# A change to a kernel

A Trainium2 kernel in raw Bass. Each change is traced through the code before it is run; then its result is given, and at the end why.

## The inputs

From the reference program:

~~~python
D_MODEL = 1024
BATCH = 1
SEQ = 256
DEPTH = 2
DEC_BATCH = 8
DEC_SEQ = 8
PAST_LEN = 1024
PAGE_SIZE = 128
D_MIX = D_MODEL
D_A = D_MIX // 2
H_A = 4
DV_A = D_A // H_A
DQK_A = DV_A // 2
D_B = D_MIX - D_A
H_B = 4
DK_B = D_B // H_B
DV_B = D_B // H_B
CONV_W = 4
CHUNK = 64
Q_BLOCK = 128
D_FF = 2816
N_EXPERTS = 8
TOP_K = 2
D_FF_E = 2816
ALPHA = (2 * DEPTH) ** 0.25
BETA_INIT = (8 * DEPTH) ** -0.25
LN_EPS = 1e-5
N_DENSE = (DEPTH + 1) // 2
N_MOE = DEPTH // 2
A_Q = 2 * H_A * DQK_A
A_K = 2 * H_A * DQK_A
A_V = H_A * DV_A
B_QKV = 3 * D_B
B_BETA = H_B
B_DECAY = H_B
B_GATE = D_B
D_IN = A_Q + A_K + A_V + B_QKV + B_BETA + B_DECAY + B_GATE
SPLIT_IDX = (A_Q, A_Q + A_K, A_Q + A_K + A_V, A_Q + A_K + A_V + B_QKV,
             A_Q + A_K + A_V + B_QKV + B_BETA, A_Q + A_K + A_V + B_QKV + B_BETA + B_DECAY)
kernel_name = 'hymba_diffattn_gdn_deepnorm_adaln_step'
~~~

The reference program's inputs, by name, type and shape:

~~~text
x_prompt: float32 [1, 256, 1024]
x_sample: float32 [8, 8, 1024]
cache_k: float32 [2, 80, 128, 4, 128]
cache_v: float32 [2, 80, 128, 4, 128]
state_conv: float32 [2, 8, 3, 1536]
state_delta: float32 [2, 8, 4, 128, 128]
page_table: int32 [8, 8]
c_prompt: float32 [1, 1024]
c_sample: float32 [8, 1024]
w_in: float32 [2, 1024, 3592]
w_out: float32 [2, 1024, 1024]
lam_params: float32 [2, 4, 64]
subln_a: float32 [2, 128]
conv_w: float32 [2, 4, 1536]
a_log: float32 [2, 4]
dt_bias: float32 [2, 4]
norm_b: float32 [2, 128]
ada_w: float32 [2, 1024, 6144]
ada_b: float32 [2, 6144]
ln1_g: float32 [2, 1024]
ln1_b: float32 [2, 1024]
ln2_g: float32 [2, 1024]
ln2_b: float32 [2, 1024]
dense_w_up: float32 [1, 1024, 5632]
dense_w_down: float32 [1, 2816, 1024]
moe_router: float32 [1, 1024, 8]
moe_router_b: float32 [1, 8]
moe_w_up: float32 [1, 8, 1024, 5632]
moe_w_down: float32 [1, 8, 2816, 1024]
~~~

## The kernel

This version passes the check below. Parts that the changes do not touch are left out, as marked.

~~~python
from contextlib import ExitStack
import math
import numpy as np
import concourse.bass as bass
from concourse import mybir
ALU = mybir.AluOpType
ACT = mybir.ActivationFunctionType
AX = mybir.AxisListType
F32 = mybir.dt.float32
I32 = mybir.dt.int32
P = 128
D = 1024
KT = D // P
SEQ = 256
NSEQ = 8
DSEQ = 8
NS = NSEQ * DSEQ
# ... lines 18 to 21 left out
PAST = 1024
PAGE = 128
NPG = PAST // PAGE
NPOOL = 80
# ... lines 26 to 38 left out
RING = 6
CH = 256
# ... lines 41 to 55 left out
C_ID, C_TRI, C_TRIS, C_SAME, C_LEV = 0, 128, 256, 320, 384
C_SEQM = C_LEV + 7 * 128
# ... lines 58 to 64 left out
NC = C_QV + 8
NPAIR = NSEQ // 2
# ... lines 67 to 85 left out
def constant_tables():
# ... lines 87 to 113 left out
    ds = (np.arange(PAST)[None, :] - (PAST + rt[:, None])).astype(np.float32)
# ... lines 115 to 122 left out
class Chain:
    def __init__(self, eng, sem):
        self.eng, self.sem, self.n, self.extra, self.start = eng, sem, 0, 0, 0
    def __call__(self, ins):
        self.n += 1
        ins.then_inc(self.sem, 1)
        self.eng.wait_ge(self.sem, self.extra + self.n)
    def loop(self, reg, per):
        self.extra, self.start = reg * per, self.n
    def done(self, per, times):
        assert self.n - self.start == per, (self.n - self.start, per)
        self.extra, self.n = 0, self.start + per * times
def trunk_kernel(nc, x_p, x_s, cache_k, cache_v, st_conv, st_delta, ptab, c_p, c_s, w_in, w_out, lam_p,
# ... lines 136 to 138 left out
    with ExitStack() as ctx:
        def sb(name, shape, dt=F32):
            return ctx.enter_context(nc.sbuf_tensor(name, shape, dt))
        def sem(name):
            return ctx.enter_context(nc.semaphore(name))
# ... lines 144 to 154 left out
        xrow = big[:, 0:3 * D].rearrange("p (a n) -> p a n", a=3)
        yrow = xrow
        ring = sb("ring", [P, RING, KT * CH])
# ... lines 158 to 170 left out
        tail = piece(12 * 27).rearrange("p (f n) -> p f n", f=12)
# ... lines 172 to 174 left out
        C = sb("C", [P, NC])
# ... lines 176 to 200 left out
        vring = cut(8 * 512).rearrange("p (a n) -> p a n", a=8)
        kring = cut(4 * 512).rearrange("p (a n) -> p a n", a=4)
        ktb = cut(2 * 512).rearrange("p (a n) -> p a n", a=2)
        scb = cut(2 * (PAST + NS)).rearrange("p (a n) -> p a n", a=2)
        ptb = cut(9 * P).rearrange("p (a n) -> p a n", a=9)
# ... lines 206 to 212 left out
        Gb_e, bbs, DT, LT, QK, LM, X, XT, PP, rT, rr, vn, kd, qd, oG, sG = [g4() for _ in range(16)]
# ... lines 214 to 218 left out
        kdm = (DT, LT), (LM, X)
# ... lines 220 to 236 left out
        def c3(t, a):
            return t.rearrange("p (h t) -> p h t", h=H)[:, :, 0:a]
        s_tab = sem("tables_loaded")
        s_pt = sem("page_table_loaded")
        s_ones = sem("ones_written")
        s_full = [sem(f"chunk_loaded_{i}") for i in range(RING)]
# ... lines 243 to 251 left out
        s_mean = sem("ln_mean")
# ... lines 253 to 287 left out
        s_pO = sem("p_out")
        s_qbz = sem("q_blocks_zero")
        s_qb = sem("q_blocks")
        s_kf = [sem(f"k_page_{i}") for i in range(4)]
        s_vf = [sem(f"v_page_{i}") for i in range(8)]
        s_kt = sem("k_page_transposed")
        s_ktA = sem("k_page_copied_act")
        s_kmm = sem("k_page_scored")
        s_sS = sem("s_scores")
        s_sM = sem("s_max")
# ... lines 298 to 351 left out
        s_tab2 = sem("late_tables_loaded")
# ... lines 353 to 371 left out
        s_yT = sem("y_rows_psum")
        s_y = sem("y_rows")
        s_out = sem("outputs_stored")
        s_cd = sem("dve_chain")
        s_ca = sem("act_chain")
        s_cp = sem("pool_chain")
        block = ctx.enter_context(nc.Block())
        def full(pos, e=0):
            return s_full[pos % RING], 16 * (pos // RING + 1) + e * (16 * MLP_POS // RING)
        def chunk(pos):
            return ring[:, pos % RING, :].rearrange("p (k n) -> p k n", n=CH)
        def ada_pos(l, q, k):
            if q == 0:
                return k if l == 0 else POS_NEXT + k
            return POS_ADA[l] + KT * (q - 1) + k
        def ada_src(l, q, k):
            return ada_w[l][k * P:(k + 1) * P, ADA_W * q:ADA_W * (q + 1)]
        def mods(l, half=0, gate=False):
            return s_modev, 2 * (3 * l + (2 if half else 1 if gate else 0) + 1)
        def moe_full(p, i):
            n = POS_MLP[1] + p
            return s_full[n % RING], 16 * (n // RING + 1) + i * (16 * PAIR_POS // RING)
        def moe_slot(p, nk, W):
            return ring[:, (POS_MLP[1] + p) % RING, 0:nk * W].rearrange("p (k n) -> p k n", n=W)
# ... lines 396 to 407 left out
        def classes(eng, i):
            return [eng.value_load(cls[0:1, bass.ds(i + PAIRS * x, 1)], min_val=0, max_val=2) for x in range(2)]
        def wsrc(w, col):
            return w[:, bass.ds(col, CH)].rearrange("(k p) n -> p k n", p=P)
        N_TAB = [0, 0]
        def tables(sp):
# ... lines 414 to 423 stand in the diff
            ld(vrow[0:96, 1, :], conv_w.rearrange("l w (f p) -> (l w f) p", p=P))
            for n, v in enumerate((ln1_g, ln1_b, ln2_g, ln2_b)):
# ... lines 426 to 433 stand in the diff
            for l in range(DEPTH):
                ld_late(wba[:, l * KT:(l + 1) * KT, :], w_in[l][:, 3072:3080].rearrange("(k p) n -> p k n", p=P))
                ld_late(lamb[:, l, :], lam_p[l:l + 1].rearrange("o a b -> o (a b)").to_broadcast([P, 256]))
                ld_late(adt[:, 0, l, :], a_log[l:l + 1, :].to_broadcast([P, H]))
                ld_late(adt[:, 1, l, :], dt_bias[l:l + 1, :].to_broadcast([P, H]))
            ld_late(wr[:, 0:KT, :], m_r[0].rearrange("(k p) n -> p k n", p=P))
            ld_late(brb[:], m_rb[0:1, :].to_broadcast([P, NE]))
        N_TABLES, N_LATE = 16 * 13, 16 * 13
# ... lines 442 to 448 stand in the diff
                sp.dma_start(dst, src).then_inc(full(pos)[0], 16)
# ... lines 450 to 455 stand in the diff
                for j in range(UP):
                    for part in range(2):
                        p = pos + 2 * j + part
                        load(chunk(p), wsrc(w_up, part * FF + CH * j), p, e)
                for d in range(4):
                    for n, (f0, nf) in enumerate(DN_ROWS):
                        p = pos + 2 * UP + 3 * d + n
                        load(chunk(p)[:, 0:nf, :],
                             w_dn[f0 * P:(f0 + nf) * P, CH * d:CH * (d + 1)].rearrange("(k p) n -> p k n", p=P), p, e)
                for p in range(pos + MLP_CH, pos + MLP_POS):
                    sp.wait_ge(s_chunk, p - RING + 1 + e * MLP_POS)
                    sp.sem_inc(full(p)[0], 16)
            for l in range(DEPTH):
                if l > 0:
                    sp.wait_ge(s_chunk, POS_MLP[l - 1])
                sp.dma_start(rowb[0:24, :], st_conv[l].rearrange("s r n -> (s r) n")).then_inc(s_hist, 16)
# ... lines 472 to 475 left out
                for q in (1, 2):
                    for k in range(KT):
                        load_ada(l, q, k)
                def out_weights():
# ... lines 480 to 508 stand in the diff
                    with sp.Fori(0, PAIRS) as i:
                        ids = [sp.value_load(order[0:1, bass.ds(i + PAIRS * x, 1)], min_val=0, max_val=NE - 1) for x in range(2)]
                        ups = [mw_up[0, bass.ds(e, 1)].rearrange("o a b -> (o a) b") for e in ids]
                        dns = [mw_dn[0, bass.ds(e, 1)].rearrange("o a b -> (o a) b") for e in ids]
                        def slot(p, dst, src):
                            sp.wait_ge(s_chunk, POS_MLP[1] + p - RING + 1 + i * PAIR_POS)
                            sp.dma_start(dst, src.rearrange("(k p) n -> p k n", p=P)).then_inc(moe_full(p, i)[0], 16)
# ... lines 516 to 526 left out
                        for d0 in range(0, 12, 2):
                            for x in range(2):
                                for d in (d0, d0 + 1):
                                    f0, nf = (2 * d, 2) if d < 10 else (10 + d, 1)
                                    p = turn_of(x, 24 + d)
                                    slot(p, moe_slot(p, nf, D), dns[x][f0 * P:(f0 + nf) * P, :])
        @block.gpsimd
        def _(pool):
            link = Chain(pool, s_cp)
            nc.gpsimd.memset(onesm[:], 1.0).then_inc(s_ones, 1)
            nc.gpsimd.memset(mean1[:], 1.0 / D).then_inc(s_ones, 1)
            nc.gpsimd.memset(cols[:, 0:1], LN_EPS).then_inc(s_ones, 1)
            nc.gpsimd.memset(cols[:, 1:2], 1e-6).then_inc(s_ones, 1)
            nc.gpsimd.memset(cols[:, 2:3], -0.5 * math.log(P)).then_inc(s_ones, 1)
            nc.gpsimd.memset(cols[:, 3:4], 1.0).then_inc(s_ones, 1)
            nc.gpsimd.memset(small[:], 0.0).then_inc(s_ones, 1)
            nc.gpsimd.memset(siluC[:], 0.0).then_inc(s_ones, 1)
            nc.gpsimd.memset(wba[:, DEPTH * KT:, :], 0.0).then_inc(s_ones, 1)
            nc.gpsimd.memset(wr[:, KT:, :], 0.0).then_inc(s_ones, 1)
            pool.wait_ge(s_pt, 16)
            def store(dst, src):
                pool.dma_start(dst, src).then_inc(s_out, 16)
            for l in range(DEPTH):
# ... lines 550 to 553 left out
                def pages(s):
                    for p in range(NPG):
                        pg = pool.value_load(pt_sb[0:1, bass.ds(s * NPG + p, 1)], min_val=0, max_val=NPOOL - 1)
                        if p >= 4 or not isinstance(s, int) or s > 0 or l > 0:
                            pool.wait_ge(s_kt, 64 * l + s * NPG + p - 3)
                        pool.dma_start(kring[:, p % 4, :], cache_k[l, bass.ds(pg, 1)].rearrange("o k h d -> (o k) (h d)")
                                       ).then_inc(s_kf[p % 4], 16)
                pages(0)
                with pool.Fori(1, NSEQ) as s:
# ... lines 563 to 565 left out
                store(v_s[l].rearrange("s t h d -> (s t) (h d)"), va[0:NS, 2, :])
                pool.wait_ge(s_kst, l + 1)
                store(k_p[l, 0].rearrange("(a p) h d -> p a (h d)", p=P), kst[:, 0:2, :])
                store(k_s[l].rearrange("s t h d -> (s t) (h d)"), kst[0:NS, 2, :])
# ... lines 570 to 580 left out
            store(y_p[0].rearrange("(a p) n -> p a n", p=P), yrow[:, 0:2, :])
            store(y_s.rearrange("s t n -> (s t) n"), yrow[0:NS, 2, :])
            pool.wait_ge(s_out, 16 * 18)
# ... lines 584 to 594 stand in the diff
                    m = mm(ps[:, 1, 0:NTOK], mean1[:], sq[:, k, :], start=(k == 0), stop=(k == KT - 1))
                m.then_inc(s_var, 1)
            def take(pos, e=0):
                pe.wait_ge(*full(pos, e))
                return chunk(pos)
            def fill(n, b):
                for _ in range(n):
                    mm(ps[:, b, 0:P], onesm[:], mean1[:], start=True, stop=True)
            def two_tiles(w, b, rhs, n=NTOK, nk=KT, first=True, last=True):
                for o in range(2):
                    for k in range(nk):
                        m = mm(ps[:, b + o, 0:n], w[:, k, o * P:(o + 1) * P], rhs[:, k, 0:n],
                               start=(first and k == 0), stop=(last and k == nk - 1))
# ... lines 608 to 614 left out
            def narrow_rows(n, b):
                pe.wait_ge(s_narc, n + 1)
                for t, (c0, nt) in enumerate(TILES):
                    m = mm(ps[0:nt, b, 8 * t:8 * t + 8], lnv[:, c0:c0 + nt], C[:, C_GRP:C_GRP + 8], start=True, stop=True)
                return m
            def h_ready(m):
                fill(14, 3)
                pe.wait_ge(s_h, KT * (m + 1))
                pe.wait_ge(s_hs, m + 1)
            def up(pos, e, nff, rhs, n):
                for j in range(UP):
# ... lines 626 to 628 left out
                    w = take(pos + 2 * j, e)
                    two_tiles(w, b, rhs, n).then_inc(s_chunk, 1)
                    w = take(pos + 2 * j + 1, e)
                    two_tiles(w, b + 2, rhs, n).then_inc(s_chunk, 1)
                pe.wait_ge(s_ff, nff + UP)
            def dense():
                up(POS_MLP[0], 0, 0, hT, NTOK)
                for d in range(4):
                    for i, (f0, nf) in enumerate(DN_ROWS):
                        w = take(POS_MLP[0] + 2 * UP + 3 * d + i)
                        for o in range(2):
                            for k in range(nf):
# ... lines 641 to 646 stand in the diff
            def pack(ci, cj, i):
                N = places(ci, cj)[3]
                pe.wait_ge(s_prep, i + 1)
# ... lines 650 to 654 left out
            def big_slot(ci, j, i, h):
# ... lines 656 to 676 left out
                elif h == 1:
                    m.then_inc(s_chunk, 1 + 2 * q)
                elif q == 1:
# ... lines 680 to 773 left out
            def experts(ci, cj, i):
# ... lines 775 to 789 left out
                for d0 in range(0, 12, 2):
# ... lines 791 to 794 left out
                        turn_small(cj, 2, i)
                    for d in (d0, d0 + 1):
# ... lines 797 to 802 stand in the diff
                m = tr(ps[:, 0, b * P:b * P + n], vrow[0:n, b, :], ident[0:n, 0:n])
            m.then_inc(s_vecT, 1)
            for k in range(KT):
                if k >= 4:
                    pe.wait_ge(s_lnin, k - 3)
                for t, (c0, nt) in enumerate(TILES):
                    m = tr(ps[:, 1 + k % 4, c0:c0 + nt], xrow[0:nt, t, k * P:(k + 1) * P], ident[0:nt, 0:nt])
                m.then_inc(s_xt, 1)
            pe.wait_ge(s_silc, 1)
            def ada_rows(l, q, k, bank):
                pos = ada_pos(l, q, k)
                pe.wait_ge(*full(pos))
                for g in range(4):
                    m = mm(ps[32 * g:32 * g + 32, bank, :], siluC[:, k, :], ring[:, pos % RING, 512 * g:512 * (g + 1)],
# ... lines 817 to 825 left out
            for k in range(KT):
                ada_rows(0, 0, k, 6)
                if k == 1:
                    ln(0)
            ada_turn(0, 0, 5)
            for l in range(DEPTH):
                if l > 0:
                    ln(4 * l)
# ... lines 834 to 837 left out
                if l == 0:
                    pe.wait_ge(s_tab2, N_LATE)
# ... lines 840 to 920 left out
                def turn_key(i, n):
# ... lines 922 to 925 left out
                    for h in range(H):
                        m = tr(ps[:, n % 2, h * P:(h + 1) * P], kring[:, n % 4, h * P:(h + 1) * P], ident)
                    m.then_inc(s_kt, 1)
                def score_page(i, n):
                    g = NPAIR * l + i
                    a, p = n // NPG, n % NPG
                    if n == 0:
                        turn_key(i, 0)
                    if n + 1 < 2 * NPG:
                        turn_key(i, n + 1)
                    if n == 0:
                        pe.wait_ge(s_qb, g + 1)
                        if not (l == 0 and isinstance(i, int) and i == 0):
# ... lines 939 to 944 left out
                def score_new():
                    for a in range(2):
                        for h in range(H):
                            m = mm(ps[32 * h:32 * h + 32, 4, 0:NS], qbd[:, a, h, :], pA[:, 4 + h, SEQ:NTOK], start=(a == 0), stop=(a == 1))
                    m.then_inc(s_sS, 1)
                def turn_probs(i):
                    g = NPAIR * l + i
                    pe.wait_ge(s_sP, g + 1)
                    if isinstance(i, int) and i == 0:
                        pe.wait_ge(*mods(l, 1))
                    if not (l == 0 and isinstance(i, int) and i == 0):
                        pe.wait_ge(s_sO, g)
                    for p in range(NPG):
                        tr(ps[:, 5 + p // 4, (p % 4) * P:(p % 4 + 1) * P], scb[:, 0, p * P:(p + 1) * P], ident)
                    tr(ps[0:64, 4, P:2 * P], scb[:, 0, PAST:PAST + NS], ident).then_inc(s_sT, 1)
                def value_page(i, n):
                    g = NPAIR * l + i
                    a, p = n // NPG, n % NPG
                    if n == 0:
                        pe.wait_ge(s_sTc, g + 1)
# ... lines 965 to 972 stand in the diff
                            m = mm(out(h), ptb[0:NS, 8, 32 * h:32 * h + 32], va[0:NS, 2, h * P:(h + 1) * P], start=False, stop=True)
                        m.then_inc(s_sV, 1)
                def turn_out(i):
                    g = NPAIR * l + i
                    for a in range(2):
                        pe.wait_ge(s_ob, 2 * g + a + 1)
                        m = mm(ps[:, 6, 32 * a:32 * (a + 1)], ob[:, a, :], C[:, C_PAIR + 32 * a:C_PAIR + 32 * (a + 1)],
                               start=True, stop=True)
                    m.then_inc(s_oT, 1)
                def pair(i):
                    for n in range(LEAD):
                        score_page(i + 1, n)
                    turn_probs(i)
                    for n in range(LEAD, LEAD + 2):
                        score_page(i + 1, n)
                    for n in range(2 * NPG):
                        value_page(i, n)
                        if n + LEAD + 2 < 2 * NPG:
                            score_page(i + 1, n + LEAD + 2)
                            if n + LEAD + 2 == 2 * NPG - 1:
                                score_new()
                    turn_out(i)
                for n in range(2 * NPG):
                    score_page(0, n)
                score_new()
                pair(0)
                with pe.Fori(1, NPAIR - 1) as i:
                    pair(i)
                turn_probs(NPAIR - 1)
                for n in range(2 * NPG):
                    value_page(NPAIR - 1, n)
                turn_out(NPAIR - 1)
                def next_rows(ks):
                    if l == 0:
                        for k in ks:
# ... lines 1008 to 1082 left out
                def outputs(T):
# ... lines 1084 to 1089 left out
                    if smp:
# ... lines 1091 to 1101 left out
                        for h in range(H):
                            for b in range(2):
                                m = mm(ps[:, 6, h * P + 64 * b:h * P + 64 * b + 64], Rsb[:, 512 * b + h * P:512 * b + (h + 1) * P],
                                       C[:, C_KQ:C_KQ + 64], start=True, stop=True)
# ... lines 1106 to 1113 left out
                    fill(4 if smp or (l == 0 and T == 0) else 7, spare)
                    pe.wait_ge(s_gRc, n + 1)
                    for h in range(H):
                        m = tr(ps[0:nt, 2, h * P:(h + 1) * P], c3(rT, nt)[:, h, :], ident)
                    m.then_inc(s_gRt, 1)
                    fill(2, spare)
                    pe.wait_ge(s_gr, n + 1)
                    for h in range(H):
                        m = mm(ps[0:nt, 3, h * P:(h + 1) * P], c3(XT_, nt)[0:nt, h, :], c3(rr, P)[0:nt, h, :], start=True, stop=True)
                    m.then_inc(s_gV, 1)
                    fill(2, spare)
                    pe.wait_ge(s_gv, n + 1)
                    if not smp:
                        pe.wait_ge(s_gkd, n + 1)
                        for h in range(H):
                            m = mm(ps[:, 5, h * P:(h + 1) * P], c3(kd_, P)[0:nt, h, :], c3(vn, P)[0:nt, h, :], start=True, stop=True)
                        m.then_inc(s_gS, 1)
                    for h in range(H):
                        m = mm(ps[:, 4, h * P:h * P + nt], c3(vn, P)[0:nt, h, :], c3(QK_, nt)[0:nt, h, :], start=True, stop=smp)
                        if not smp:
                            m = mm(ps[:, 4, h * P:h * P + nt], Sp[:, h, :], c3(qd_, nt)[:, h, :], start=False, stop=True)
                    m.then_inc(s_gO, 1)
                    if smp:
                        for h in range(H):
                            pe.wait_ge(s_gkm, H * l + h + 1)
                            if h >= 2:
# ... lines 1140 to 1147 stand in the diff
                    pe.wait_ge(s_goq, n + 1)
                    mm(ps[:, 7, 0:H * nt], onesm[:], sG[:, 0:H * nt], start=True, stop=True).then_inc(s_gos, 1)
                prepare(0)
                next_rows((6, 7))
                fill(8 if l == 0 else 20, 6)
# ... lines 1153 to 1159 left out
                fill(14, 6)
# ... lines 1161 to 1165 left out
                fill(10, 0)
                pe.wait_ge(s_mB, 3 * (l + 1))
                pe.wait_ge(s_mA, H * (l + 1))
# ... lines 1169 to 1175 stand in the diff
                    dense()
                else:
                    narrow(wr, 7)
# ... lines 1179 to 1190 left out
                        m = mm(ps[:, 7, 24:32], onesm[0:nu, :], route[0:nu, 0, u, 0:NE], start=(u == 0), stop=(u == 2))
                    m.then_inc(s_pos, 1)
                    pe.wait_ge(s_hr, 4)
# ... lines 1194 to 1200 stand in the diff
                    m = tr(ps[0:nt, 2 * t + k // 4, (k % 4) * P:(k % 4 + 1) * P], xT[:, k, c0:c0 + nt], ident)
                m.then_inc(s_yT, 1)
        @block.scalar
        def _(act):
            A = nc.scalar.activation
            link = Chain(act, s_ca)
            def ln_exp_table():
                nc.scalar.preload_act_table_set("natural_log_exp_and_others")
            def ln_stats(n):
                for p in range(4):
                    act.wait_ge(s_xc, 4 * n + p + 1)
                    A(sq[:, 2 * p:2 * p + 2, :], xc[:, 2 * p:2 * p + 2, :], ACT.Square).then_inc(s_sq, 1)
                act.wait_ge(s_var, n + 1)
                link(A(lnv[:], ps[:, 1, 0:NTOK], ACT.Ln, bias=cols[:, 0:1]))
                A(rstd[:, 0, :], lnv[:], ACT.Exp, scale=-0.5).then_inc(s_rstd, 1)
            def ln_mod(n, l, half):
                if n > 0:
                    ln_stats(n)
                act.wait_ge(*mods(l, half))
                for k in range(KT):
                    act.wait_ge(s_xn, 4 * n + k // 2 + 1)
                    A(hT[:, k, 0:SEQ], xc[:, k, 0:SEQ], ACT.Identity, scale=mod[:, l, 24 * half + 8 + k, 0:1],
                      bias=mod[:, l, 24 * half + k, 0:1]).then_inc(s_h, 1)
            def ln_post(n, l, half):
                ln_stats(n)
                for k in range(KT):
                    act.wait_ge(s_xn, 4 * n + k // 2 + 1)
                    c = 32 * half + 8 * l + k
                    A(xT[:, k, :], xc[:, k, :], ACT.Identity, scale=vecT[:, 2, c:c + 1],
                      bias=vecT[:, 2, c + 16:c + 17]).then_inc(s_lnin, 1)
            def rinv(out, psum, scale, bias, last):
# ... lines 1232 to 1240 stand in the diff
            A(vecT[:, 0, 0:100], ps[:, 0, 0:100], ACT.Copy).then_inc(s_vec, 1)
            A(vecT[:, 1, 0:96], ps[:, 0, P:P + 96], ACT.Copy).then_inc(s_vec, 1)
# ... lines 1243 to 1245 left out
            ln_exp_table()
            def mod_rows(l, q, bank):
                act.wait_ge(s_chunk, ada_pos(l, q, KT - 1) + 1)
# ... lines 1249 to 1256 stand in the diff
                A(lamw[:, 2:4], lamw[:, 0:2], ACT.Exp).then_inc(s_lam, 1)
                if l == 0:
# ... lines 1259 to 1265 left out
                for c in range(N_WIN):
# ... lines 1267 to 1271 left out
                    elif c < 10:
# ... lines 1273 to 1275 left out
                        A(tail[:, f:f + 2, 0:3], pB[:, f:f + 2, SEQ:SEQ + 3], ACT.Copy)
                        A(tail[:, f:f + 2, 3:27].rearrange("p f (s r) -> p f s r", r=3), pBs[:, f:f + 2, :, 8:11], ACT.Copy
# ... lines 1278 to 1285 left out
                ln_exp_table()
# ... lines 1287 to 1325 left out
                def pair_q(i):
                    if l or not (isinstance(i, int) and i == 0):
                        act.wait_ge(s_sS, NPAIR * l + i)
                    for a in range(2):
                        for m_ in range(2):
                            r = slice(64 * m_, 64 * m_ + 64)
                            m = A(qbd[r, a, :, 16 * a + 8 * m_:16 * a + 8 * m_ + 8],
                                  pA[r, 0:H, bass.ds(SEQ + a * DSEQ + i * (2 * DSEQ), DSEQ)], ACT.Copy)
                    m.then_inc(s_qb, 1)
                def pair_k(i, ns):
                    g = NPAIR * l + i
                    for n in ns:
                        act.wait_ge(s_kt, 16 * g + n + 1)
                        if not (l == 0 and isinstance(i, int) and i == 0 and n < 2):
                            act.wait_ge(s_kmm, 16 * g + n - 1)
                        A(ktb[:, n % 2, :], ps[:, n % 2, :], ACT.Copy).then_inc(s_ktA, 1)
                def pair_exp(i):
                    act.wait_ge(s_sM, NPAIR * l + i + 1)
                    A(scb[:, 0, :], scb[:, 0, :], ACT.Exp, bias=small[:, 108:109], accum_out=small[:, 110:111]).then_inc(s_sE, 1)
                def probs_out(i):
                    g = NPAIR * l + i
                    act.wait_ge(s_sT, g + 1)
                    if l or not (isinstance(i, int) and i == 0):
                        act.wait_ge(s_sV, 2 * g)
                    A(ptb[:, 0:4, :], ps[:, 5, :].rearrange("p (a n) -> p a n", a=4), ACT.Copy).then_inc(s_sTc, 1)
                def rows_out(i, a):
                    act.wait_ge(s_sV, 2 * (NPAIR * l + i) + a + 1)
                    A(ob[:, a, :], ps[:, 7 - 2 * a, 0:P], ACT.Copy).then_inc(s_ob, 1)
                def turned_out(i):
# ... lines 1355 to 1378 stand in the diff
                turned_out(NPAIR - 1)
                act.wait_ge(s_sO, NPAIR * (l + 1))
# ... lines 1381 to 1392 left out
                def prepare(T):
# ... lines 1394 to 1399 left out
                    link(A(c3(Gb_, nt), c3(ps[:, 1, :], nt), ACT.Exp))
                    link(A(c3(DT_, nt)[0:nt], c3(DT_, nt)[0:nt], ACT.Exp))
# ... lines 1402 to 1404 left out
                    for h in range(H):
                        m = A(c3(kd_, P)[0:nt, h, :], ps[0:nt, 5, h * P:(h + 1) * P], ACT.Copy, scale=small[0:nt, 120 + h:121 + h])
                    m.then_inc(s_gkd, 1)
                def levels(tiles):
                    nt = TILES[tiles[0]][1]
                    for v in range(3 if tiles[0] == 2 else 7):
                        for x, T in enumerate(tiles):
                            i0 = 17 * l + (14 if T == 2 else 0) + len(tiles) * v + x
                            act.wait_ge(s_g1, i0 + 1)
                            A(c3(PREP[T][10], nt)[0:nt], c3(ps[0:nt, LEVEL_BANKS[T][0], :], nt), ACT.Copy).then_inc(s_g1c, 1)
                def outputs(T):
# ... lines 1416 to 1429 left out
                    A(vn[0:nt, :], ps[0:nt, 3, :], ACT.Copy).then_inc(s_gv, 1)
# ... lines 1431 to 1437 left out
                    A(sG[:, 0:H * nt].rearrange("p (h t) -> p h t", h=H), c3(oG, nt), ACT.Square).then_inc(s_goq, 1)
# ... lines 1439 to 1453 left out
                def silu(pos, e, n0, n, first):
                    for j in range(UP):
                        act.wait_ge(s_chunk, pos + 2 * j + 1 + e * MLP_POS)
# ... lines 1457 to 1541 left out
        def _(dve):
            V = nc.vector
            link = Chain(dve, s_cd)
            def ln(n):
                dve.wait_ge(s_mean, n + 1)
                for p in range(4):
                    V.tensor_tensor(xc[:, 2 * p:2 * p + 2, :], xT[:, 2 * p:2 * p + 2, :],
                                    ps[:, 0:1, 0:NTOK].to_broadcast([P, 2, NTOK]), ALU.subtract).then_inc(s_xc, 1)
                dve.wait_ge(s_rstd, n + 1)
                for p in range(4):
                    V.tensor_tensor(xc[:, 2 * p:2 * p + 2, :], xc[:, 2 * p:2 * p + 2, :],
                                    rstd[:, 0:1, :].to_broadcast([P, 2, NTOK]), ALU.mult).then_inc(s_xn, 1)
            def seqs(t):
                return t.rearrange("p k (s r) -> p k s r", r=DSEQ)
            def per_seq(l, f0, nf):
                m = mod[:, l, f0:f0 + nf, 1:9].rearrange("p k (s o) -> p k s o", o=1)
                return m.to_broadcast([P, nf, NSEQ, DSEQ])
            def ln_mod(n, l, half):
                if n > 0:
                    ln(n)
                dve.wait_ge(*mods(l, half))
                dve.wait_ge(s_xn, 4 * (n + 1))
                link(V.tensor_tensor(seqs(hT[:, :, SEQ:]), seqs(xc[:, :, SEQ:]), per_seq(l, 24 * half + 8, 8), ALU.mult))
                V.tensor_tensor(seqs(hT[:, :, SEQ:]), seqs(hT[:, :, SEQ:]), per_seq(l, 24 * half, 8), ALU.add).then_inc(s_hs, 1)
                V.tensor_scalar(xT[:], xT[:], ALPHA, None, ALU.mult).then_inc(s_xa, 1)
            def residual(src, k0, l, half):
                g0 = 24 * half + 16 + k0
                if k0 == 0:
                    dve.wait_ge(*mods(l, half, True))
                for o in range(2):
                    V.scalar_tensor_tensor(out=xT[:, k0 + o, 0:SEQ], in0=src[:, o, 0:SEQ], scalar=mod[:, l, g0 + o, 0:1],
                                           in1=xT[:, k0 + o, 0:SEQ], op0=ALU.mult, op1=ALU.add)
                t = seqs(ctmp[:, :, 0:NS])
                dve.wait_ge(s_lnin, KT * (4 * l + 2 * half + 1) + k0)
                link(V.tensor_tensor(t, seqs(src[:, :, SEQ:NTOK]), per_seq(l, g0, 2), ALU.mult))
                V.tensor_tensor(xT[:, k0:k0 + 2, SEQ:], xT[:, k0:k0 + 2, SEQ:], ctmp[:, :, 0:NS], ALU.add).then_inc(s_lnin, 2)
# ... lines 1578 to 1581 left out
            def mod_add(l, q, bank):
                dve.wait_ge(s_adT, 3 * l + q + 1)
                for h in range(2):
                    f = 16 * q + 8 * h
                    V.scalar_tensor_tensor(out=mod[:, l, f:f + 8, :], in0=ps[:, bank, 72 * h:72 * h + 72].rearrange("p (f j) -> p f j", j=9),
# ... lines 1587 to 1594 stand in the diff
                    m = V.tensor_reduce(lamw[:, a:a + 1], ctmp[:, 0, 0:64], AX.X, ALU.add)
                    if a == 0:
                        link(m)
# ... lines 1598 to 1601 left out
                link(V.scalar_tensor_tensor(out=lamc[:, l, 1:2], in0=C[:, C_ROW + 2:C_ROW + 3], scalar=lamc[:, l, 0:1],
                                            in1=C[:, C_ROW + 1:C_ROW + 2], op0=ALU.mult, op1=ALU.add))
# ... lines 1604 to 1630 left out
                V.tensor_copy(small[0:NS, 16:24], ps[0:NS, 7, 16:24]).then_inc(s_bae, 1)
# ... lines 1632 to 1650 left out
                V.tensor_copy(kst[0:NS, 2, :], ps[0:NS, 2, :]).then_inc(s_kst, 1)
# ... lines 1652 to 1694 left out
                def pair(i):
                    g = NPAIR * l + i
                    dve.wait_ge(s_sS, g + 1)
                    if l or not (isinstance(i, int) and i == 0):
                        dve.wait_ge(s_sT, g)
                    V.scalar_tensor_tensor(out=scb[:, 0, 0:PAST], in0=dS[:], scalar=C[:, C_ROW:C_ROW + 1],
                                           in1=ps[:, 2:4, :].rearrange("p a n -> p (a n)"), op0=ALU.mult, op1=ALU.add)
                    link(V.scalar_tensor_tensor(out=scb[:, 0, PAST:PAST + NS], in0=dN[:, bass.ds(i, 1), :].rearrange("p o n -> p (o n)"),
                                                scalar=C[:, C_ROW:C_ROW + 1], in1=ps[:, 4, 0:NS], op0=ALU.mult, op1=ALU.add))
                    V.tensor_reduce(small[:, 108:109], scb[:, 0, :], AX.X, ALU.max, negate=True).then_inc(s_sM, 1)
                    dve.wait_ge(s_sE, g + 1)
                    link(V.reciprocal(small[:, 110:111], small[:, 110:111]))
                    V.tensor_scalar(scb[:, 0, :], scb[:, 0, :], small[:, 110:111], lamc[:, l, 1:2], ALU.mult, ALU.mult).then_inc(s_sP, 1)
                    dve.wait_ge(s_sT, g + 1)
                    if l or not (isinstance(i, int) and i == 0):
                        dve.wait_ge(s_sV, 2 * g)
                    V.tensor_copy(ptb[0:64, 8, :], ps[0:64, 4, P:2 * P])
                    V.tensor_copy(ptb[:, 4:8, :], ps[:, 6, :].rearrange("p (a n) -> p a n", a=4)).then_inc(s_sTd, 1)
# ... lines 1713 to 1727 left out
                def level_mask(T, v):
                    nt = TILES[T][1]
                    lm = C[0:nt, C_LEV + v * P:C_LEV + v * P + nt].rearrange("p (o t) -> p o t", o=1).to_broadcast([nt, H, nt])
                    V.tensor_tensor(c3(PREP[T][8], nt)[0:nt], c3(PREP[T][7], nt)[0:nt], lm, ALU.mult).then_inc(s_lm, 1)
# ... lines 1732 to 1756 left out
                def levels(tiles):
                    nt = TILES[tiles[0]][1]
                    lev = 3 if tiles[0] == 2 else 7
                    for v in range(lev):
                        for x, T in enumerate(tiles):
                            i0 = 17 * l + (14 if T == 2 else 0) + len(tiles) * v + x
                            X_, XT_ = c3(PREP[T][9], nt)[0:nt], c3(PREP[T][3], nt)[0:nt]
# ... lines 1764 to 1767 left out
                            if v + 1 < lev:
                                V.tensor_tensor(X_, X_, c3(ps[0:nt, LEVEL_BANKS[T][1], :], nt), ALU.subtract)
                            V.tensor_tensor(XT_, XT_, c3(ps[0:nt, LEVEL_BANKS[T][2], :], nt), ALU.subtract).then_inc(s_g2c, 1)
                def right_side(T):
# ... lines 1772 to 1774 left out
                    if T == 2:
                        kS = ps[:, 6, :].rearrange("p (h b q n) -> p h b q n", h=H, b=2, q=2)[:, :, :, 0, :]
                        halves = lambda t: t.rearrange("p h (b n) -> p h b n", b=2)
                        link(V.tensor_tensor(halves(c3(rT, nt)), kS, halves(c3(Gb_, nt)), ALU.mult))
                    else:
                        link(V.tensor_tensor(c3(rT, nt), c3(ps[:, 1, :], nt), c3(Gb_, nt), ALU.mult))
                    link(V.tensor_tensor(c3(rT, nt), pB[:, 8:12, c0:c0 + nt], c3(rT, nt), ALU.subtract))
                    V.tensor_tensor(c3(rT, nt), c3(rT, nt), c3(bbs_, nt), ALU.mult).then_inc(s_gRc, 1)
                def prompt_state(T):
# ... lines 1784 to 1786 left out
                    for h in range(H):
                        m = V.scalar_tensor_tensor(out=Sp[:, h, :], in0=Sp[:, h, :], scalar=c3(PREP[T][0], nt)[:, h, nt - 1:nt],
                                                   in1=ps[:, 5, h * P:(h + 1) * P], op0=ALU.mult, op1=ALU.add)
                    m.then_inc(s_gSc, 1)
                def sample_states():
# ... lines 1792 to 1800 stand in the diff
                    dve.wait_ge(s_gkd, 3 * l + 3)
                    masked_keys(0)
                    masked_keys(1)
                    dve.wait_ge(s_gO, 3 * l + 3)
                    V.tensor_tensor(c3(oG, nt), c3(ps[:, 4, :], nt), c3(qd, nt), ALU.add).then_inc(s_goa, 1)
                    for h in range(H):
                        dve.wait_ge(s_gS, 6 * l + 3 + h)
                        for s in range(NSEQ):
                            V.scalar_tensor_tensor(out=Ss[:, s, h, :], in0=Ss[:, s, h, :], scalar=c3(Gb_e, nt)[:, h, 8 * s + 7:8 * s + 8],
# ... lines 1810 to 1813 left out
                def mix(T):
# ... lines 1815 to 1817 left out
                    link(V.tensor_tensor(c3(oG, nt), c3(oG, nt), g3, ALU.mult))
                    V.scalar_tensor_tensor(out=mixT[:, 4:8, c0:c0 + nt], in0=c3(oG, nt), scalar=vecT[:, 0, 98 + l:99 + l],
# ... lines 1820 to 1835 left out
                V.memset(kqp[:, :, NSEQ:NSEQ + 1, :], 0.0)
# ... lines 1837 to 1851 left out
                def swiglu(pos, e, n0, n, js):
                    for j in js:
                        dve.wait_ge(s_sil, n0 + j + 1)
                        dve.wait_ge(s_chunk, pos + 2 * j + 2 + e * MLP_POS)
# ... lines 1856 to 1917 left out
                def pair(i, final=False):
                    if not final:
                        dve.wait_ge(s_xeT, KT * (i + 1))
                        prepare_pair(i + 1)
                    eb, es = ids(i)
                    by_pair(dve, *classes(dve, i), lambda ci, cj: experts(ci, cj, i, eb, es))
                    for k in range(KT):
                        dve.wait_ge(s_cb, KT * i + k + 1)
                        dve.wait_ge(s_fa, KT * (i + 1))
                        V.tensor_tensor(mixT[:, k, :], mixT[:, k, :], ps[:, k, 0:NTOK], ALU.add).then_inc(s_fa, 1)
# ... lines 1928 to 2025 left out
~~~

## The check

Each version is built for the chip and then run in the instruction-level simulator with its race detector on. The run must end, and the outputs must be finite and agree with the reference within bounds. A version can fail by a data race, a semaphore race, a deadlock, NaN or inf, wrong values, a read of memory that it has not written, or a refusal by the build. The simulator fills memory that was never written with NaN and refuses most reads of bytes that still belong to an earlier tile.

## Change 1, to the kernel above

~~~diff
--- before.py
+++ after.py
@@ -414,10 +414,9 @@
             def ld(dst, src):
                 N_TAB[0] += 16
                 sp.dma_start(dst, src).then_inc(s_tab, 16)
-            def ld_late(dst, src):
-                N_TAB[1] += 16
-                sp.dma_start(dst, src).then_inc(s_tab2, 16)
             ld(C[:], t_c)
+            ld(xrow[:, 0:2, :], x_p[0].rearrange("(a p) n -> p a n", p=P))
+            ld(xrow[0:NS, 2, :], x_s.rearrange("s t n -> (s t) n"))
             ld(vrow[0:96, 0, :], ada_b.rearrange("l (f p) -> (l f) p", p=P))
             ld(vrow[96:98, 0, :], subln)
             ld(vrow[98:100, 0, :], norm_b)
@@ -426,8 +425,10 @@
                 ld(vrow[16 * n:16 * n + 16, 2, :], v.rearrange("l (f p) -> (l f) p", p=P))
             ld(vrow[0:8, 3, :], c_p.rearrange("a (f p) -> (a f) p", p=P))
             ld(vrow[8:72, 3, :], c_s.rearrange("a (f p) -> (a f) p", p=P))
-            ld(xrow[:, 0:2, :], x_p[0].rearrange("(a p) n -> p a n", p=P))
-            ld(xrow[0:NS, 2, :], x_s.rearrange("s t n -> (s t) n"))
+        def late_tables(act):
+            def ld_late(dst, src):
+                N_TAB[1] += 16
+                act.dma_start(dst, src).then_inc(s_tab2, 16)
             ld_late(dP[:], t_dp.rearrange("p (a n) -> p a n", a=2))
             ld_late(dS[:], t_ds)
             ld_late(dN[:], t_dn.rearrange("p (a n) -> p a n", a=NPAIR))
@@ -442,7 +443,7 @@
         @block.sync
         def _(sp):
             tables(sp)
-            assert N_TAB == [N_TABLES, N_LATE], N_TAB
+            assert N_TAB[0] == N_TABLES, N_TAB
             sp.dma_start(pt_sb[:], ptab.rearrange("(o a) b -> o (a b)", o=1)).then_inc(s_pt, 16)
             def load(dst, src, pos, e=0):
                 sp.wait_ge(s_chunk, pos - RING + 1 + e * MLP_POS)
@@ -450,6 +451,9 @@
             def load_ada(l, q, k):
                 pos = ada_pos(l, q, k)
                 load(ring[:, pos % RING, :], ada_src(l, q, k), pos)
+            for k in range(RING):
+                pos = ada_pos(0, 0, k)
+                sp.dma_start(ring[:, pos % RING, :], ada_src(0, 0, k)).then_inc(full(pos)[0], 16)
             for k in range(RING, KT):
                 load_ada(0, 0, k)
             def mlp(w_up, w_dn, pos, e=0):
@@ -480,29 +484,29 @@
                     for c in range(4):
                         load(chunk(POS_WO[l] + c), wsrc(w_out[l], CH * c), POS_WO[l] + c)
                 if l == 0:
-                    for k in range(RING):
-                        load_ada(1, 0, k)
-                else:
-                    out_weights()
-                if l == 0:
                     sp.wait_ge(s_pt, 16)
                 else:
                     sp.wait_ge(s_mB, 3 * l)
                     sp.wait_ge(s_out, 16 * 8 * l)
-                def v_pages(s):
+                def v_pages(s, last=False):
                     for p in range(NPG):
                         pg = sp.value_load(pt_sb[0:1, bass.ds(s * NPG + p, 1)], min_val=0, max_val=NPOOL - 1)
-                        if l or not isinstance(s, int):
+                        if last and p >= 4:
+                            sp.wait_ge(s_kt, 64 * l + 57 + p)
+                        elif l or not isinstance(s, int) or s:
                             sp.wait_ge(s_vd, 64 * l + s * NPG + p - 7)
-                        sp.dma_start(vring[:, p, :], cache_v[l, bass.ds(pg, 1)].rearrange("o k h d -> (o k) (h d)")
+                        home = kring[:, p - 4, :] if last and p >= 4 else vring[:, p, :]
+                        sp.dma_start(home, cache_v[l, bass.ds(pg, 1)].rearrange("o k h d -> (o k) (h d)")
                                      ).then_inc(s_vf[p], 16)
                 v_pages(0)
-                with sp.Fori(1, NSEQ) as s:
+                with sp.Fori(1, NSEQ - 1) as s:
                     v_pages(s)
+                v_pages(NSEQ - 1, True)
                 if l == 0:
-                    for k in range(RING, KT):
+                    for k in range(KT):
                         load_ada(1, 0, k)
-                    out_weights()
+                out_weights()
+                if l == 0:
                     mlp(dw_up[0], dw_dn[0], POS_MLP[0])
                 else:
                     sp.wait_ge(s_route, 1)
@@ -584,11 +588,14 @@
         @block.tensor
         def _(pe):
             mm, tr = nc.tensor.matmul, nc.tensor.transpose
-            def ln(n):
-                for k in range(KT):
+            def ln_mean(n, ks):
+                for k in ks:
                     pe.wait_ge(s_lnin, KT * n + k + 1)
                     m = mm(ps[:, 0, 0:NTOK], mean1[:], xT[:, k, :], start=(k == 0), stop=(k == KT - 1))
-                m.then_inc(s_mean, 1)
+                    if k == KT - 1:
+                        m.then_inc(s_mean, 1)
+            def ln(n, k0=0):
+                ln_mean(n, range(k0, KT))
                 for k in range(KT):
                     if k % 2 == 0:
                         pe.wait_ge(s_sq, 4 * n + k // 2 + 1)
@@ -641,6 +648,8 @@
                                 m = mm(ps[:, 2 * d + o, 0:NTOK], w[:, k, o * P:(o + 1) * P], ff[:, f0 + k, :],
                                        start=(i == 0 and k == 0), stop=(i == 2 and k == nf - 1))
                         m.then_inc(s_chunk, 1 + (MLP_POS - MLP_CH if d == 3 and i == 2 else 0))
+                    if d:
+                        ln_mean(3, (2 * d - 2, 2 * d - 1))
             def take_moe(p, i, nk, W):
                 pe.wait_ge(*moe_full(p, i))
                 return moe_slot(p, nk, W)
@@ -797,6 +806,8 @@
                         down_small(cj, d, i)
                 gates(ci, cj, i)
                 combine(ci, cj, i)
+            pe.wait_ge(s_ones, 2)
+            fill(24, 7)
             pe.wait_ge(s_tab, N_TABLES)
             pe.wait_ge(s_ones, 10)
             for b, n in enumerate((100, 96, 64, 72)):
@@ -965,8 +976,9 @@
                         pe.wait_ge(s_sTd, g + 1)
                     out = lambda h: ps[32 * h:32 * h + 32, 7 - 2 * a, 0:P]
                     pe.wait_ge(s_vf[p], 16 * (2 * g + a + 1))
+                    page = kring[:, p - 4, :] if isinstance(i, int) and i == NPAIR - 1 and n >= NPG + 4 else vring[:, p, :]
                     for h in range(H):
-                        m = mm(out(h), ptb[:, p, 32 * h:32 * h + 32], vring[:, p, h * P:(h + 1) * P], start=(p == 0), stop=False)
+                        m = mm(out(h), ptb[:, p, 32 * h:32 * h + 32], page[:, h * P:(h + 1) * P], start=(p == 0), stop=False)
                     m.then_inc(s_vd, 1)
                     if p == NPG - 1:
                         for h in range(H):
@@ -1140,8 +1152,8 @@
                                 pe.wait_ge(s_gSc, 34 * l + 2 + 8 * (h - 1))
                             for s in range(NSEQ):
                                 m = mm(ps[:, (5, 2)[h % 2] + s // 4, (s % 4) * P:(s % 4 + 1) * P],
-                                       kdm[h % 2][s // 4][0:nt, (s % 4) * P:(s % 4 + 1) * P],
-                                       c3(vn, P)[0:nt, h, :], start=True, stop=True)
+                                       kdm[h % 2][s // 4][:, (s % 4) * P:(s % 4 + 1) * P],
+                                       c3(vn, P)[:, h, :], start=True, stop=True)
                             m.then_inc(s_gS, 1)
                     if not smp:
                         fill(4, spare)
@@ -1169,7 +1181,9 @@
                 for c in range(4):
                     w = take(POS_WO[l] + c)
                     two_tiles(w, 2 * c, mixT).then_inc(s_chunk, 1)
-                ln(4 * l + 1)
+                    if c:
+                        ln_mean(4 * l + 1, (2 * c - 2, 2 * c - 1))
+                ln(4 * l + 1, 6)
                 ln(4 * l + 2)
                 h_ready(2 * l + 1)
                 if l == 0:
@@ -1194,7 +1208,7 @@
                     pe.wait_ge(s_route, 2)
                     with pe.Fori(0, PAIRS) as i:
                         by_pair(pe, *classes(pe, i), lambda ci, cj: experts(ci, cj, i))
-                ln(4 * l + 3)
+                ln(4 * l + 3, 6 if l == 0 else 0)
             pe.wait_ge(s_lnin, KT * 8 + KT)
             for t, (c0, nt) in enumerate(TILES):
                 for k in range(KT):
@@ -1232,9 +1246,6 @@
                 act.wait_ge(*last)
                 link(A(lnv[:, 0:psum.shape[-1]], psum, ACT.Ln, scale=scale, bias=cols[:, 1:2]))
                 return A(out, lnv[:, 0:psum.shape[-1]], ACT.Exp, scale=-0.5, **({"bias": bias} if bias is not None else {}))
-            for k in range(RING):
-                pos = ada_pos(0, 0, k)
-                nc.scalar.dma_start(ring[:, pos % RING, :], ada_src(0, 0, k)).then_inc(full(pos)[0], 16)
             act.wait_ge(s_vecT, 1)
             act.wait_ge(s_ones, 10)
             cps = ps[:, 0, 3 * P:3 * P + 72]
@@ -1249,8 +1260,10 @@
                 if l or q:
                     act.wait_ge(s_adT, 3 * l + q)
                 A(mrow, ps[:, bank, :], ACT.Copy).then_inc(s_adE, 1)
+            late_tables(act)
+            assert N_TAB[1] == N_LATE, N_TAB
+            ln_stats(0)
             act.wait_ge(s_tab2, N_LATE)
-            ln_stats(0)
             for l in range(DEPTH):
                 act.wait_ge(s_vec, 3)
                 act.wait_ge(s_lam, 3 * l + 1)
@@ -1355,24 +1368,21 @@
                     act.wait_ge(s_oT, NPAIR * l + i + 1)
                     A(oA[:, :, bass.ds(SEQ + i * (2 * DSEQ), 2 * DSEQ)].rearrange("p h (a t) -> p h a t", a=2),
                       ps[:, 6, 0:64].rearrange("p (a h t) -> p h a t", a=2, h=H), ACT.Copy).then_inc(s_sO, 1)
-                def pair(i):
+                pair_q(0)
+                pair_k(0, range(2 * NPG))
+                for i in range(NPAIR - 1):
                     pair_q(i + 1)
                     pair_k(i + 1, range(0, LEAD - 1))
-                    pair_exp(i)
+                    if i == 0:
+                        pair_exp(0)
                     pair_k(i + 1, range(LEAD - 1, LEAD + 1))
                     probs_out(i)
                     pair_k(i + 1, range(LEAD + 1, LEAD + 2 + NPG))
                     rows_out(i, 0)
                     pair_k(i + 1, range(LEAD + 2 + NPG, 2 * NPG))
+                    pair_exp(i + 1)
                     rows_out(i, 1)
                     turned_out(i)
-                pair_q(0)
-                pair_k(0, range(2 * NPG))
-                pair(0)
-                with act.Fori(1, NPAIR - 1) as i:
-                    pair(i)
-                ln_exp_table()
-                pair_exp(NPAIR - 1)
                 probs_out(NPAIR - 1)
                 rows_out(NPAIR - 1, 0)
                 rows_out(NPAIR - 1, 1)
@@ -1587,8 +1597,8 @@
                                            scalar=1.0 if (q, h) in ((0, 1), (2, 0)) else 0.0,
                                            in1=vecT[:, 0, 48 * l + f:48 * l + f + 8].rearrange("p (f o) -> p f o", o=1).to_broadcast([P, 8, 9]),
                                            op0=ALU.add, op1=ALU.add).then_inc(s_modev, 1)
+            ln(0)
             dve.wait_ge(s_tab2, N_LATE)
-            ln(0)
             for l in range(DEPTH):
                 for a in range(2):
                     link(V.tensor_tensor(ctmp[:, 0, 0:64], lamb[:, l, 128 * a:128 * a + 64], lamb[:, l, 128 * a + 64:128 * a + 128], ALU.mult))
@@ -1792,9 +1802,9 @@
                     nt = NS
                     def masked_keys(h):
                         for half in range(2):
-                            m = V.tensor_tensor(kdm[h % 2][half][0:nt, :].rearrange("p (s k) -> p s k", s=4),
-                                                c3(kd, P)[0:nt, h:h + 1, :].to_broadcast([nt, 4, P]),
-                                                C[0:nt, C_SEQM + 4 * half:C_SEQM + 4 * half + 4].rearrange("p (s o) -> p s o", o=1).to_broadcast([nt, 4, P]),
+                            m = V.tensor_tensor(kdm[h % 2][half].rearrange("p (s k) -> p s k", s=4),
+                                                c3(kd, P)[:, h:h + 1, :].to_broadcast([P, 4, P]),
+                                                C[:, C_SEQM + 4 * half:C_SEQM + 4 * half + 4].rearrange("p (s o) -> p s o", o=1).to_broadcast([P, 4, P]),
                                                 ALU.mult)
                         m.then_inc(s_gkm, 1)
                     dve.wait_ge(s_gR, 3 * l + 3)
~~~

### Trace

**Step 1. Hunks in order.**
1. `tables`: x loads move to second place; `ld_late` becomes `late_tables(act)`, on the scalar queue, incrementing `s_tab2`.
2. The `block.sync` assert covers `N_TAB[0]` only; six ada loads into ring slots 0 to 5 move from scalar to sync (`s_full`).
3. SP: `load_ada(1, 0, k)` and `out_weights` move behind the V pages; pages 4 to 7 of sequence 7 go into `kring`.
4. PE: `ln_mean(n, ks)` is split out; it is called from `dense` and the output projection (bank 0, `s_mean`, `s_lnin`).
5. PE: `fill(24, 7)` after `s_ones` 2.
6. `value_page` picks `kring` or `vring`.
7. Sample state: `kdm`, `vn`, `kd` and the mask are used on all 128 partitions (PE, DVE).
8. ACT: the pair loop is unrolled, `pair_exp(i + 1)` comes before `rows_out(i, 1)`, one `ln_exp_table()` goes.
9. ACT and DVE: `ln_stats(0)` and `ln(0)` come before the `s_tab2` wait.

**Step 2. Table counts.** `ld`: C 1, x 2, ada_b, subln and norm_b 3, conv_w 1, ln 4, c_p and c_s 2, total 13, matching `N_TABLES`. Late: dP, dS, dN 3, four per layer 8, wr and brb 2, total 13. Both asserts hold. The `s_tab2` waits ask for the full 208, so no partial DMA count is trusted. The memsets of `wba` and `wr` take column ranges the DMAs do not.

Could late issue deadlock? ACT reaches `late_tables` after waits on `s_vecT` and `s_ones`. PE asks for `s_tab2` only in layer 0, after `ada_turn(0, 0, 5)`. `ln(0)` and `ln_stats(0)` use `xT`, `cols`, `xc` and banks 0 and 1, no late table. `lamb` is read after the moved DVE wait.

**Step 3. Ring start.** SP loads positions 0 to 5 without a wait, each slot on its own `s_full`; position 6 then waits `s_chunk` 1. Nothing else fills those slots first, since the ACT loop is gone.

**Step 4. Warm-up fill.** It reads `onesm` and `mean1`, the first two of the ten memsets, all incremented by one engine. `s_ones >= 2` covers both. Bank 7 has no earlier reader.

**Step 5. SP order.** Does moving the weights behind the V pages close a cycle? SP's last page waits are `s_vd` 64l+52 (p=3) and `s_kt` 64l+64 (p=7). Both come from PE work inside attention, while the layer's `next_rows` and `take(POS_WO[l] + c)` follow attention. No cycle shows. Ring positions still rise in order: POS_NEXT, POS_WO, POS_MLP.

**Step 6. V pages in `kring`.** Sequence 7, p=4: K page index 60 sat in slot 0 and is turned when `s_kt` = 64l+61. The wait is `64 * l + 57 + p` = 64l+61. For p=7 it is 64l+64, index 63, slot 3. Exact.
- Vring, p=0..3 of sequence 7: wait 64l+49+p, the count after sequence 6's page p. Middle trip s=3, p=5: 64l+22, page index 21 read. Exact.
- Layer 1, s=0: wait 57+p. For p<4 this is the read of index 56+p; for p>=4 vring last held index 48+p, covered.
- PE: `i == NPAIR - 1 and n >= NPG + 4` gives a=1, p=4..7, the same pages. The `s_vf[p]` target is 16*(8l+8), one increment per sequence, eight per layer.

Can Pool overwrite these V pages in layer 1? `pages(0)` waits `s_kt` 64+p-3 = 61 at p=0, which does not cover the V read at `s_vd` 61 to 64. Lines 550-553 and 570-580, where Pool waits before layer 1 and after layer 0's stores, are left out. The printed SP counterpart waits `s_mB` 3 and eight stores. Eight stores per layer, of which four show or are implied before 570, suggest state stores there that follow the delta phase, which PE reaches after `value_page`. An open risk, not a shown fault.

Could delta tiles overlay `kring`? The `region` layout is in part left out. ACT waits `s_sO, NPAIR * (l + 1)` before going on, and that follows the final value pages; DVE's lines are unseen.

**Step 7. Early means, output projection.** Chunk 0 lands in banks 0 and 1. After chunk 1 (banks 2, 3) PE waits `s_lnin` 8n+1, n=4l+1. `residual` for k0=0 adds 2 on its last instruction, after reading banks 0 and 1, giving 8n+2. So bank 0 is read out before the start matmul. Chunks 2 and 3 use banks 4 to 7, so the open group in bank 0 keeps its bits: the Trainium skill says a first matmul clears its own bank only. The k sets are (0,1), (2,3), (4,5), then `ln(..., 6)` does 6 and 7, stop at 7, `s_mean` once.

Does PE's wait for `residual` hang? The gate modulation it needs is earlier: `turn_probs` already waited `mods(l, 1)`, whose count exceeds the gate's. The DVE call loops are left out, but `residual` takes two tiles and waits `+ k0`, the shape of a per-chunk call.

**Step 8. Dense.** n=3: `s_lnin` is 24 after `ln_post(1)`; residual gives 26, and the waits ask 25 and 26. d=1..3 write banks 2 to 7. `ln(4 * l + 3, 6 if l == 0 else 0)` restarts fully after the experts. Consistent.

**Step 9. ACT pair order.** For i=0: `pair_exp(0)` still precedes `probs_out(0)`. Then `pair_exp(1)` waits `s_sM` 4l+2. DVE needs `s_sS` 4l+2 from `score_new`, which PE reaches inside `pair(0)` before `turn_out(0)`; every `pair_k(1, ...)` is already issued, and `score_new` needs no `s_ob`. DVE's pair 0 end needs `s_sT`, not `rows_out`. No cycle. i=2 issues `pair_exp(3)`, so the tail needs none. `scb` is rewritten only after DVE waits `s_sT, g`, and `small[:, 110:111]` is consumed by DVE earlier. Bank 5 is rewritten after `s_sO`, which follows `rows_out`. The removed preload leaves Copy and Exp under the set loaded before attention.

**Step 10. 128 partitions in the sample state.** Question: are rows 64 to 127 of `kd` and `vn` finite, and is the mask zero there? `vn[0:nt, :]` was written for the 128-row prompt tiles, with the sample last (`s_gS, 6 * l + 3 + h`). Rows 64 to 127 of `vn` hold tile values, finite. For `kd`, ACT writes `c3(kd_, P)[0:nt, h, :]`; whether a prompt tile uses this very `kd` lies in the left-out PREP lines. NaN there would survive a zero mask. The mask's upper rows lie in left-out table code; an eight-sequence mask by row has no sequence there. `masked_keys` writes all 128 rows before PE reads them (`s_gkm`). The rearrange without a slice is legal, as `c3` does it on the same tiles.

**Step 11. Weighing.** No printed line yields a fault. The riskiest access is the read of `kd` rows 64 to 127, partly closed by the prompt tiles' full-height writes; next is the `kring` reuse, whose front is closed by `sp.wait_ge(s_kt, 64 * l + 57 + p)`. The forecast is a pass, with NaN or a race at layer 1's first K pages as the alternatives.

Verdict before the run: it passes the check (chance of passing: 77 in 100).

### Result

The version failed with a semaphore race.

~~~text
SemaphoreRace: SP (I-513) increments semaphore 165:v_page_4 from 112 to 128 and is not ordered after PE (I-4052)'s wait for it >= 112, which can be met by SP (I-369) (incremented it to 112) and also by this update: on hardware the wait may pass after either.
~~~

## Trying a fix

The message names two updates that can meet PE's wait for 112 on `v_page_4`: SP's 96 to 112, for sequence 6, and its 112 to 128, for sequence 7. In `value_page`, g=3, a=0 gives 16*(6+0+1)=112. The second DMA is issued after `sp.wait_ge(s_kt, 64 * l + 57 + p)`, which is 61 at p=4. That orders it after the turn of K page 60, not after PE's V wait or the earlier DMA's completion. The old `s_vd` wait gave that order, and change 1 replaced it here. Pages 5 to 7 and layer 1 share the slip. The repair can order the last increment after the wait or after the counted increments. The latter, full `s_vf[p]`, keeps the early load; an `s_vd` wait would delay it until sequence 6's page is consumed.

~~~diff
--- before.py
+++ after.py
@@ -494,4 +494,5 @@
                         if last and p >= 4:
                             sp.wait_ge(s_kt, 64 * l + 57 + p)
+                            sp.wait_ge(s_vf[p], 16 * (8 * l + NSEQ - 1))
                         elif l or not isinstance(s, int) or s:
                             sp.wait_ge(s_vd, 64 * l + s * NPG + p - 7)
~~~

SP waits for 112 in layer 0 and 240 in layer 1 before the eighth load of each page 4 to 7, so the last increment follows all that PE's wait counts. The awaited DMAs are already issued, so no cycle arises; layer 1's first loads still follow `s_vd` 57+p. Hidden faults remain possible: Pool's reuse of `kring` in layer 1, and the sample state's upper rows of `kd` and `kdm`, which rest on left-out lines. A pass is likelier. Chance of passing: 77 in 100.

The patched version passed the check.

The run confirms that the added wait on the full `s_vf[p]` removes the semaphore race without a deadlock; the patched version was not run on a chip. This cures the fault, for pages 4 to 7 in both layers. It gives up the chance that sequence 6's and sequence 7's transfers of one page number are in flight together, and SP's later loads also stand behind the added wait. No hunk was tested alone, so none is proven, and what orders Pool's layer 1 loads into `kring` stays unprinted.

## Why change 1 failed

An increment that a wait did not count is safe when it follows that wait, or follows the increments which the wait counted. The Trainium skill's DMA page shows why: each engine adds its share separately, so two transfers on one semaphore can meet a threshold before the first has landed, and a chip could read a partly stale page. Before the change, `s_vd` 53 in layer 0 kept page 4's last increment behind PE's wait.

The trace in hindsight. Step 6 went wrong. It tested the new wait `sp.wait_ge(s_kt, 64 * l + 57 + p)` only as protection of the `kring` bytes, called it "Exact", and checked `s_vf[p]` only at its final target: "one increment per sequence, eight per layer". It took matching totals for a safe semaphore. Step 11's "No printed line yields a fault" is false for the same reason: the printed SP and PE lines hold the fault.

The replaced wait had two duties: freeing the slot, and keeping the next increment behind PE's wait for the previous one. Step 5 had already printed SP's last `s_vd` wait, 64l+52; against the 64l+53 that page 4 needed for the second duty, it is one short. That comparison was possible from the printed lines.

Step 6's open risk, Pool's layer 1 `pages(0)` over V pages, was not borne out: the patched version keeps the same Pool load lines, and the race detector reported nothing there. What orders them presumably stands in the left-out lines. Step 10's open question about `kd` did not stop the patched version either, which leaves those lines as change 1 wrote them. The 13 and 13 table loads of Step 2 hold.

To carry over. When the wait before a DMA's issue is replaced, as when the DMA moves to another buffer, check also that its completion increment still follows the consumer's wait for the previous value of the same semaphore, or the increments which that wait counts; if not, two transfers can be in flight on one count.
